# A change to a kernel

A Trainium2 kernel in Tile. Each change is traced through the code before it is run; then its result is given, and at the end why.

## The inputs

From the reference program:

~~~python
D_MODEL = 1024
BATCH = 1
SEQ = 512
DEPTH = 1
HEAD_DIM = 64
A_HEADS = 6
A_BRANCHES = ((128, 1), (512, 4), (2048, 16))
B_HEADS = 4
B_KEY_DIM = 32
B_VAL_DIM = 64
B_GATE_RANK = 16
B_GATE_TAU = 16.0
B_CHUNK = 16
C_HEADS = 6
C_BLOCK = 256
C_TOPK = 3
C_QCHUNK = 16
REL_BUCKETS = 32
REL_MAX_DIST = 2048
D_FF = 4 * D_MODEL
EPS = 1e-6
NEG_INF = -1e30
A_WIDTH = A_HEADS * HEAD_DIM
B_QK = B_HEADS * B_KEY_DIM
B_WIDTH = B_HEADS * B_VAL_DIM
C_WIDTH = C_HEADS * HEAD_DIM
MIX_WIDTH = A_WIDTH + B_WIDTH + C_WIDTH
IN_SIZES = (A_WIDTH, A_WIDTH, A_WIDTH, B_QK, B_QK, B_WIDTH, B_WIDTH, B_GATE_RANK, C_WIDTH, C_WIDTH, C_WIDTH)
IN_WIDTH = sum(IN_SIZES)
kernel_name = "hybrid_dilated_gla_moba_block"
_drawn_inputs = setup_inputs
def setup_inputs(seed: int = 0) -> dict:
    key = jax.random.key(seed)
    ks = jax.random.split(key, 14)
    f32 = jnp.float32
    nrm = lambda k, shape, s: (jax.random.normal(k, shape, f32) * s)
    return {
        "x": nrm(ks[0], (BATCH, SEQ, D_MODEL), 1.0),
        "norm1_w": 1.0 + nrm(ks[1], (DEPTH, D_MODEL), 0.02),
        "w_in": nrm(ks[2], (DEPTH, D_MODEL, IN_WIDTH), D_MODEL ** -0.5),
        "gla_w_a2": nrm(ks[3], (DEPTH, B_GATE_RANK, B_QK), B_GATE_RANK ** -0.5),
        "gla_b_a": nrm(ks[4], (DEPTH, B_QK), 0.1),
        "gla_norm_w": 1.0 + nrm(ks[5], (DEPTH, B_WIDTH), 0.02),
        "w_out": nrm(ks[6], (DEPTH, MIX_WIDTH, D_MODEL), MIX_WIDTH ** -0.5),
        "norm2_w": 1.0 + nrm(ks[7], (DEPTH, D_MODEL), 0.02),
        "w_ff1": nrm(ks[8], (DEPTH, D_MODEL, D_FF), D_MODEL ** -0.5),
        "w_ff2": nrm(ks[9], (DEPTH, D_FF, D_MODEL), D_FF ** -0.5),
        "rel_bias": nrm(ks[10], (REL_BUCKETS, A_HEADS + C_HEADS), 0.2),
        "final_norm_w": 1.0 + nrm(ks[11], (D_MODEL,), 0.02),
    }
def setup_inputs(seed=0):
    import zlib
    import numpy as np
    out = dict(_drawn_inputs(seed))
    spreads = {}
    factors = {'norm1_w': 3.58,
     'gla_b_a': 4.015,
     'gla_norm_w': 8.0,
     'norm2_w': 10.307,
     'final_norm_w': 8.026,
     'rel_bias': 3.944}
    for name, (base, spread) in spreads.items():
        noise = np.random.default_rng([zlib.crc32(name.encode()), seed]).standard_normal(out[name].shape)
        drawn = base * np.exp(spread * noise) if base else spread * noise
        out[name] = __import__('jax').numpy.asarray(drawn.astype(out[name].dtype))
    for name, factor in factors.items():
        out[name] = (out[name] * factor).astype(out[name].dtype)
    return out
~~~

## The kernel

This version passes the check below. Parts that the changes do not touch are left out, as marked.

~~~python
import math
from contextlib import ExitStack
import numpy as np
import concourse.bass as bass
import concourse.tile as tile
from concourse import mybir
from concourse._compat import with_exitstack
F32 = mybir.dt.float32
F32R = mybir.dt.float32r
I32 = mybir.dt.int32
AF = mybir.ActivationFunctionType
OP = mybir.AluOpType
AX = mybir.AxisListType
S = 512
D = 1024
KT = D // 128
NT = S // 128
NB = S // 128
EPS = 1e-6
BIG = 1e30
LEVELS = (64, 32, 16, 8, 4, 2, 1)
KBS = ((2,), (1, 3), (0,))
KO = (3, 4, 0, 1, 2, 5, 6, 7)
TAU = 1.0 / 16.0
LC, LT, LW, LN, WARM = 1.0, 0.5, 1.0, 0.0, 9
BIGS, SLOTS, WPAIRS = 25, 52, 5
NC = 4
PRODUCTS = ((0, "X", True, ((0, 0),)), (1, "Y", True, ((0, 0),)), (3, "Z", True, ((1, 1),)), (5, "Z", False, ((0, 1),)),
            (2, "X", False, ((0, 1),)), (4, "X", False, ((1, 1),)), (6, "X", False, ((1, 0),)))
class Op:
    def __init__(self, eng, method, args, kw):
        self.eng, self.method, self.args, self.kw = eng, method, args, kw
        self.out = args[0]
        outs = [args[0]]
        inner = [a for a in list(args[1:]) + [v for k, v in kw.items() if k != "accum_out"] if isinstance(a, bass.AP)]
        if kw.get("accum_out") is not None:
            outs.append(kw["accum_out"])
        if method == "tensor_tensor_reduce":
            outs.append(inner.pop())
        self.outs = [o.tensor.name for o in outs]
        self.ins = [a.tensor.name for a in inner] + (self.outs if "accum_op" in kw else [])
        n = 1
        for c in args[0].shape[1:]:
            n *= c
        if eng == "tensor":
            wide, long = inner[-1].dtype == F32, max(n, 250) / 2400
            if method != "matmul":
                self.cost = 0.109
            elif wide and inner[-1].shape[0] == 32:
                self.cost = 0.031
            elif wide:
                self.cost = 0.002 + max(n / 600 / (1 + (args[0].shape[0] == 64)), 0.21)
            elif inner[-1].shape[0] == 64:
                self.cost = max(n / 2260, 0.12) / 2
            else:
                self.cost = 0.0135 + long
        elif eng == "scalar":
            few = sum(a.shape[-1] == 1 and n > 4 for a in inner) + ("accum_out" in kw)
            self.cost = 0.09 + n / 1200 + 0.093 * few
        elif eng == "vector":
            many = method in ("tensor_scalar", "tensor_copy") and all(a.space == bass.MemoryType.SB for a in inner)
            rate = 0.52 if many else 6.25 if method == "reciprocal" else 1.04
            if method == "tensor_reduce":
                n = 512
            self.cost = 0.075 + n * rate / 1000
        elif eng == "gpsimd":
            self.cost = 0.15 + n * (0.9 if method == "memset" else 2.1) / 1000
        if method == "dma_start":
            self.cost = 0.9 if "accum_op" in kw else 0.06
            self.rate = 170e3 if "accum_op" in kw else 280e3
            self.size = 4 * n * args[0].shape[0]
class Engine:
    def __init__(self, name):
        self.name = name
    def __getattr__(self, method):
        return lambda *args, **kw: Op(self.name, method, args, kw)
class Any:
    def __init__(self, *ops, late=None):
        self.ops = ops
        self.late = late or {}
PE, ACT, DVE, POOL, SP = (Engine(n) for n in ("tensor", "scalar", "vector", "gpsimd", "sync"))
class Plan:
    LAT = 0.12
    def __init__(self, nc, resources):
        self.nc = nc
        self.clock = dict(tensor=0.0, scalar=0.0, vector=0.0, gpsimd=0.0, sync=0.0, dge=0.0, dma=0.0)
        self.ready = {}
        self.done = {}
        self.free = {k: [0.0] * n for k, n in resources.items()}
        self.streams = []
        self.now = 0.0
    def spawn(self, gen, prio=0):
        self.streams.append(dict(gen=gen, prio=prio, item=None, at=self.now, sent=None, n=len(self.streams)))
    def fire(self, key, t=None):
        self.done[key] = self.now if t is None else t
    def give(self, res):
        self.free[res].append(self.now)
    def start(self, op, at):
        return max([self.clock[op.eng], at] + [self.ready.get(n, 0.0) for n in op.ins])
    def issue(self, op, at):
        getattr(getattr(self.nc, op.eng), op.method)(*op.args, **op.kw)
        t = self.start(op, at)
        self.clock[op.eng] = end = t + op.cost
        if op.method == "dma_start":
            if "accum_op" in op.kw:
                self.clock["dma"] = max(self.clock["dma"], end + 1.0) + op.size / op.rate
            else:
                self.clock["dge"] = max(self.clock["dge"], t) + 0.47
                self.clock["dma"] = max(self.clock["dma"], self.clock["dge"] + 0.65) + op.size / op.rate
            end = self.clock["dma"] + 0.9
        for n in op.outs:
            self.ready[n] = max(self.ready.get(n, 0.0), end + self.LAT)
        return end
    def best(self, st):
        def end(o):
            return self.start(o, st["at"]) + o.cost + st["item"].late.get(o.eng, 0.0)
        return min(st["item"].ops, key=end) if isinstance(st["item"], Any) else st["item"]
    def run(self):
        while self.streams:
            cand, moved = None, False
            for st in list(self.streams):
                while True:
                    if st["item"] is None:
                        try:
                            moved = True
                            self.now = st["sent"] if st["sent"] is not None else st["at"]
                            st["item"] = st["gen"].send(st["sent"])
                        except StopIteration:
                            self.streams.remove(st)
                            break
                    it = st["item"]
                    if isinstance(it, tuple):
                        kind, key = it
                        if kind == "prio":
                            st["prio"] = key
                        elif kind == "wait":
                            if key not in self.done:
                                break
                            st["at"] = max(st["at"], self.done[key])
                        else:
                            if not self.free[key]:
                                break
                            t = min(self.free[key])
                            self.free[key].remove(t)
                            st["at"] = max(st["at"], t)
                        st["sent"], st["item"] = st["at"], None
                        continue
                    o = self.best(st)
                    first = o[0] if isinstance(o, list) else o
                    t = max(self.start(x, st["at"]) for x in (o if isinstance(o, list) else [o]))
                    if cand is None or (t, st["prio"], st["n"]) < cand[:3]:
                        cand = (t, st["prio"], st["n"], st, o)
                    break
            if cand is None:
                if moved:
                    continue
                if self.streams:
                    raise RuntimeError("streams wait for ever")
                return
            t, _, _, st, o = cand
            end = 0.0
            for x in o if isinstance(o, list) else [o]:
                end = max(end, self.issue(x, t))
            st["item"], st["sent"] = None, end
@with_exitstack
def hybrid_block_kernel(ctx: ExitStack, tc: tile.TileContext, xT_d, x_d, w0_d, wv_d, wqk_d, wo_d, w1_d, w2_d,
                        nw_d, ba_d, wa2_d, gw_d, fw_d, rb_d, oh_d, cst_d, lm_d, out_d):
    nc = tc.nc
    consts = ctx.enter_context(tc.tile_pool(name="consts", bufs=1))
    wp = ctx.enter_context(tc.tile_pool(name="wp", bufs=BIGS))
    sp = ctx.enter_context(tc.tile_pool(name="sp", bufs=1))
    dr = ctx.enter_context(tc.tile_pool(name="dr", bufs=1, space=bass.MemoryType.DRAM))
    ps = ctx.enter_context(tc.tile_pool(name="ps", bufs=2, space=bass.MemoryType.PSUM))
    ctx.enter_context(tc.manual_schedule())
    BANKS = dict(mm=2, s=2, pt=2, o=1, g=1)
    plan = Plan(nc, dict(BANKS, raw=3, w=WPAIRS, big=BIGS, raw2=3, part=5, lev=4, cnt=1))
    spawn, fire, give = plan.spawn, plan.fire, plan.give
    late = dict(copy=LC, tt=LT)
    def slot(name, dt=F32, shape=(128, 512)):
        return sp.tile(list(shape), dt, name=name, tag="slot", bufs=SLOTS)
    def big(name, dt=F32, shape=(128, 1024)):
        return wp.tile(list(shape), dt, name=name, tag="big", bufs=BIGS)
    def small(name, shape):
        return sp.tile(list(shape), F32, name=name, tag="small_" + "_".join(map(str, shape)), bufs=16 if shape[1] <= 2 else 3)
    def bank(tag, name):
        return ps.tile([128, 512], F32, name=name, tag=tag, bufs=BANKS[tag])
    def f32(ap):
        return ap.bitcast(F32)
    def copy(out, src):
        return Any(ACT.activation(out, src, AF.Copy), DVE.tensor_copy(out, src), late=dict(vector=late["copy"]))
    def tt(out, a, b, op, dve=None):
        return Any(DVE.tensor_tensor(out, a, b, op=op), POOL.tensor_tensor(out, a, b, op=op),
                   late=dict(vector=late["tt"] if dve is None else dve))
    nw = consts.tile([128, 2, KT], F32)
    hsel = consts.tile([128, 4], F32)
    bav = consts.tile([128, 1], F32)
    ones = consts.tile([128, 128], F32)
    eps = consts.tile([128, 1], F32)
    rstd = consts.tile([128, NT], F32)
    nrstd = consts.tile([128, NT], F32)
    cst, smask, misc = slot("cst"), slot("smask"), slot("misc")
    ident, flip, bmask = cst[:, 0:128], cst[:, 128:256], cst[:, 256:512]
    rb, wa2, gw = misc[:, 0:128], misc[:, 128:256], misc[:, 256:512]
    lmask = slot("lmask", I32, (128, len(LEVELS), 64))
    oneh = [slot("oneh", shape=(128, 320)) for _ in range(2)]
    alT = slot("alT", shape=(128, 512))
    xT = [slot("xT") for _ in range(KT)]
    tab = dr.tile([12, 640], F32, name="tab")
    R, Rn8, ssx = slot("R"), slot("Rn8"), slot("ssx")
    xh = [slot("xh", F32R) for _ in range(KT)]
    xl = [slot("xl", F32R) for _ in range(KT)]
    w0 = []
    pieces = []
    loaded = {}
    raws = {}
    def piece(key, src, n=1024):
        pieces.append((key, src, n))
    def fetch():
        for key, src, n in pieces:
            if key[0] == "x":
                yield SP.dma_start(xT[key[1]], src)
                fire(("x", key[1]))
                continue
            if key[0] == "x3":
                x3[key[1:]] = slot("x3")
                yield SP.dma_start(x3[key[1:]], src)
                continue
            yield ("take", "raw")
            yield ("take", "big")
            raw = raws[key] = big("wraw")
            yield SP.dma_start(raw[:, :n], src)
            fire(("raw", key))
    def parts(key, src, n=1024):
        yield ("take", "w")
        yield ("take", "big")
        yield ("take", "big")
        hi = big("wh", F32R)
        lo = big("wl", F32R)
        loaded[key] = (hi, lo)
        yield (DVE.tensor_copy(hi[:, :n], src[:, :n]) if key == ("0", 0) else ACT.activation(hi[:, :n], src[:, :n], AF.Copy))
        fire(("wh", key))
        yield DVE.tensor_tensor(lo[:, :n], src[:, :n], f32(hi[:, :n]), op=OP.subtract)
        fire(("w", key))
    def give_w():
        give("w")
        give("big")
        give("big")
    def cut():
        for key, src, n in pieces:
            if key[0] in ("x", "x3"):
                continue
            yield ("wait", ("raw", key))
            yield from parts(key, raws.pop(key), n)
            give("raw")
            give("big")
    units = [(i, c) for c in range(NC) for i in (1, 2)]
    quads = {}
    B = {}
    def quad_d(u, q, ip):
        return (w1_d if u[0] == 1 else w2_d)[u[1], q[0], q[1], ip]
    def fetch_ff():
        for u in units:
            for ip in range(2):
                spawn(sums_ff(u, ip), 0.5 if u == units[0] else 4)
            for n, q in loads[0 if u == units[0] else u[0]]:
                for ip in range(2):
                    yield ("take", "raw2")
                    yield ("take", "big")
                    quads[u, n, ip] = t = big("wraw")
                    yield SP.dma_start(t, quad_d(u, q, ip))
                    fire(("quad", u, n, ip))
    def give_raw():
        give("big")
        give("raw2")
    def sums_ff(u, ip):
        def plus(t, q):
            yield POOL.dma_start(t, quad_d(u, q, ip), accum_op=OP.add)
        def add(a, b):
            yield DVE.tensor_tensor(a, a, b, op=OP.add)
        def made(n, t):
            B[u, n, ip] = t
            fire(("B", u, n, ip))
        def done(n):
            yield ("wait", ("cut", u, n, ip))
        def loaded_(n):
            yield ("wait", ("quad", u, n, ip))
            return quads[u, n, ip]
        t = yield from loaded_(0)
        made(0, t)
        made(1, (yield from loaded_(1)))
        if u == units[0]:
            give_after(u, 0, ip)
            t = yield from loaded_(3)
            yield from plus(t, (0, 1))
            made(3, t)
            made(5, (yield from loaded_(5)))
            give_after(u, 5, ip)
            b12 = yield from loaded_(4)
            yield from plus(b12, (1, 1))
            made(4, b12)
            yield from done(3)
            yield from plus(t, (1, 1))
            made(2, t)
        else:
            b12 = None
            if u[0] == 1:
                b12 = yield from loaded_(4)
            b22 = yield from loaded_(5)
            made(5, b22)
            yield from done(0)
            yield from (add(t, b12) if b12 else plus(t, (0, 1)))
            made(3, t)
            yield from done(3)
            yield from plus(t, (1, 1))
            made(2, t)
            if b12:
                yield from add(b12, b22)
                made(4, b12)
                give_after(u, 5, ip)
            else:
                yield from done(5)
                yield from plus(b22, (0, 1))
                made(4, b22)
        yield from done(2)
        yield from plus(t, (1, 0))
        made(6, t)
    loads = {0: ((0, (0, 0)), (1, (1, 0)), (3, (0, 0)), (5, (1, 1)), (4, (0, 1))),
             1: ((0, (0, 0)), (1, (1, 0)), (4, (0, 1)), (5, (1, 1))),
             2: ((0, (0, 0)), (1, (1, 0)), (5, (1, 1)))}
    def give_after(u, n, ip):
        def stream():
            yield ("wait", ("cut", u, n, ip))
            give_raw()
        spawn(stream(), 0)
    def cut_ff():
        for u in units:
            for o, (n, *_) in enumerate(PRODUCTS):
                if u == units[0] or u == units[1]:
                    yield ("prio", 0.5 if u == units[0] else 3)
                if u == units[-1]:
                    if o == 0:
                        for _ in range(3):
                            give("w")
                    yield ("prio", 1.5 + o)
                for ip in range(2):
                    yield ("wait", ("B", u, n, ip))
                    yield from parts((u, n, ip), B[u, n, ip])
                    fire(("cut", u, n, ip))
                    if n in (1, 4, 6):
                        give_raw()
    def scaled_x(k):
        yield ("wait", ("x", k))
        yield ACT.activation(xh[k], xT[k], AF.Copy, scale=nw[:, 0, k:k + 1])
        fire(("xh", k))
        if k == 0:
            yield ("wait", ("wh", ("0", 0)))
        yield DVE.scalar_tensor_tensor(xl[k], xT[k], nw[:, 0, k:k + 1], f32(xh[k]), op0=OP.mult, op1=OP.subtract)
        fire(("xl", k))
        sq = ssx if k == 0 else slot("sq")
        if k:
            yield ("wait", ("ssx", k - 1))
        yield ACT.activation(sq, xT[k], AF.Square)
        if k:
            yield DVE.tensor_tensor(ssx, ssx, sq, op=OP.add)
        fire(("ssx", k))
    def newton(y, m, t):
        yield DVE.tensor_tensor(t, y, y, op=OP.mult)
        yield DVE.scalar_tensor_tensor(t, t, -0.5, m, op0=OP.mult, op1=OP.mult)
        yield DVE.scalar_tensor_tensor(y, t, 1.5, y, op0=OP.add, op1=OP.mult)
    def rsqrt(y, m, t):
        yield ACT.activation(y, m, AF.Ln)
        yield ACT.activation(y, y, AF.Exp, scale=-0.5)
        yield from newton(y, m, t)
    def load_small():
        yield ("wait", ("xh", 1))
        for t, d in ((cst, cst_d[:, 0:512]), (smask, cst_d[:, 512:1024]), (hsel, cst_d[:, 1024:1028]), (rb[:34, :12], rb_d),
                     (bav, ba_d), (wa2[:16], wa2_d)):
            yield POOL.dma_start(t, d)
        for i in range(2):
            yield POOL.dma_start(oneh[i][:34], oh_d[:, i * 320:(i + 1) * 320])
        fire("consts")
        spawn(bias_table(oneh), 1)
        yield POOL.dma_start(lmask, lm_d)
        yield POOL.dma_start(gw, bass.AP(tensor=gw_d.tensor, offset=gw_d.offset, ap=[[0, 128], [1, 256]]))
    def row_scale():
# ... lines 386 to 389 left out
        yield [PE.matmul(rsp[:, 2 * t:2 * t + 2], ssx[:, t * 128:(t + 1) * 128], ones[:, :2], start=True, stop=True)
               for t in range(NT)]
        ss = small("ss", (128, NT))
        yield DVE.tensor_scalar(ss[:, :, None], rsp[:, :2 * NT].rearrange("p (t c) -> p t c", c=2)[:, :, :1], 1.0 / D, EPS,
                                op0=OP.mult, op1=OP.add)
        give("mm")
        yield ("wait", "consts")
        tmp = small("tmp4", (128, NT))
        yield from rsqrt(rstd, ss, tmp)
        yield DVE.tensor_scalar(nrstd, rstd, -1.0, None, op0=OP.mult)
        fire("rstd")
        diag = slot("diag")
        for t in range(NT):
            yield DVE.tensor_scalar(diag[:, t * 128:(t + 1) * 128], ident, rstd[:, t:t + 1], None, op0=OP.mult)
        yield ("wait", "first")
        yield ("take", "mm")
        rps = bank("mm", "rps")
        yield PE.matmul(rps, ones, diag, start=True, stop=True)
# ... lines 408 to 413 left out
    def bias_table(oneh):
        yield ("wait", "first")
        for i in range(2):
            yield ("take", "mm")
            vt = bank("mm", "vt")
            yield PE.matmul(vt[:, :320], rb, oneh[i], start=True, stop=True)
            vals = slot("vals", shape=(12, 320))
            yield DVE.tensor_copy(vals, vt[:12, :320])
            give("mm")
            yield POOL.dma_start(tab[:, i * 320:(i + 1) * 320], vals)
        fire("tab")
# ... lines 425 to 427 left out
    G = []
    mh, ml = [None] * 8, [None] * 8
    def mix_out(k, src, res=None):
        mh[k] = slot("mh", F32R)
        ml[k] = slot("ml", F32R)
        yield ACT.activation(mh[k], src, AF.Copy)
        yield DVE.tensor_tensor(ml[k], src, f32(mh[k]), op=OP.subtract)
        if res:
            give(res)
        fire(("mix", k))
# ... lines 438 to 442 left out
    def first():
        for k in range(KT):
# ... lines 445 to 447 left out
            for i, (xx, ww) in enumerate(((xh[k], wh), (xl[k], wh), (xh[k], wl))):
                if i:
                    yield ("wait", (("xl", k), ("w", ("0", k)))[i - 1])
                kw = dict(start=(k == 0 and i == 0), stop=(k == KT - 1 and i == 2))
                yield ([PE.matmul(acc_v[t][:, :272], xx[:, t * 128:(t + 1) * 128], ww[:, :272], **kw) for t in range(NT)]
                       + [PE.matmul(acc_q, ww[:, 272:400], xx, **kw), PE.matmul(acc_k, ww[:, 400:528], xx, **kw)])
            give_w()
# ... lines 455 to 457 left out
    def gla():
        yield ("wait", "first")
        yield ("wait", "rstd")
        yield ("wait", "consts")
        alr = small("alr", (128, NT, 16))
        for t in range(NT):
            yield DVE.tensor_scalar(alr[:, t, :], acc_v[t][:, 256:272], rstd[:, t:t + 1], None, op0=OP.mult)
        for t in range(NT):
            yield ACT.activation(vB[t // 2][:, t % 2, :], acc_v[t][:, :256], AF.Copy, scale=rstd[:, t:t + 1])
            give(("s", "s", "o", "g")[t])
        yield ("take", "g")
        alps = bank("g", "alps")
        yield [PE.transpose(alps[:16, t * 128:(t + 1) * 128], alr[:, t, :], ident) for t in range(NT)]
        yield DVE.tensor_copy(alT[:16], alps[:16, :])
        give("g")
        yield ("take", "o")
        zps = bank("o", "zps")
        yield PE.matmul(zps, wa2, alT, start=True, stop=True)
        ab = slot("ab")
        la = slot("la")
        yield ACT.activation(ab, zps, AF.Abs, bias=bav)
        yield DVE.tensor_scalar(la, zps, bav, 0.0, op0=OP.add, op1=OP.min)
# ... lines 480 to 482 left out
        yield DVE.tensor_tensor(kB, acc_k, R, op=OP.mult)
# ... lines 484 to 487 left out
        yield ACT.activation(ab, ab, AF.Exp, scale=-1.0)
        yield ACT.activation(ab, ab, AF.Ln, bias=1.0)
        yield DVE.tensor_tensor(la, la, ab, op=OP.subtract)
        b = slot("b")
        yield DVE.tensor_tensor_scan(b, smask, la, 0.0, op0=OP.mult, op1=OP.add)
# ... lines 493 to 532 left out
        for n in range(NB):
# ... lines 534 to 553 left out
            yield [PE.matmul(op_[:, h * 64:(h + 1) * 64], attn[h][:, n, :], vb[:, h * 64:(h + 1) * 64],
                             start=(h == 0), stop=(n == 0 and h == 3), skip_group_check=True) for h in range(4)]
            if n:
                yield PE.matmul(op_[:, :256], eq[:, n * 128:(n + 1) * 128], sold, start=False, stop=True, skip_group_check=True)
# ... lines 558 to 571 left out
        for f in range(2):
# ... lines 573 to 575 left out
            yield [PE.transpose(yp[:, t * 128:(t + 1) * 128], oB[t // 2][:, t % 2, f * 128:(f + 1) * 128], ident)
                   for t in range(NT)]
            spawn(mix_out(3 + f, yp, r), 1)
    def levels(b, kB, qB, lev):
# ... lines 580 to 598 left out
        yield ACT.activation(ek, ek, AF.Exp, scale=TAU)
        yield DVE.tensor_tensor(ek, kB, ek, op=OP.mult)
# ... lines 601 to 603 left out
        yield ACT.activation(eq, b, AF.Exp, scale=TAU)
        yield DVE.tensor_tensor(eq, qB, eq, op=OP.mult)
        qk = slot("qk")
        yield DVE.tensor_tensor(qk, qB, kB, op=OP.mult)
# ... lines 608 to 622 left out
    def attention():
        yield ("wait", "tab")
        yield ("wait", "attn")
        for p in range(6):
# ... lines 627 to 632 left out
            P = []
# ... lines 634 to 636 left out
            for qbs in ((3,), (2, 0), (1,)):
# ... lines 638 to 653 left out
                for qb in qbs:
                    for e in range(2):
                        spawn(softmax(P[e][qb], sps[e][:, at[qb]], nb[e][:, 384 - 128 * qb:512], (p, e, qb), qb == qbs[-1]), 1)
            give("big")
            give("big")
            if p == 4:
                give("w")
# ... lines 661 to 682 left out
    def values():
        for ps_ in ((0, 1), (2, 3), (4,), (5,)):
            for p in ps_:
                yield ("wait", ("v", p // 3, NT - 1))
                for kbs in KBS:
                    for e in range(2):
# ... lines 689 to 709 left out
    def softmax(P, s, nb, key, last):
        mn, z, rz = (small(x, (128, 1)) for x in ("mn", "z", "rz"))
        yield DVE.tensor_tensor_reduce(P, s, nb, 1.0, 3e38, OP.add, OP.min, mn)
        if last:
            give("s")
        yield ACT.activation(P, P, AF.Exp, bias=mn, scale=-1.0, accum_out=z)
        yield DVE.reciprocal(rz, z)
        yield Any(DVE.tensor_scalar(P, P, rz, None, op0=OP.mult), ACT.activation(P, P, AF.Copy, scale=rz),
                  late=dict(vector=LN))
        fire(key)
    def turned(pt, n, off, kbs, key):
        th = slot("th")
        yield Any(ACT.activation(th[:, :n], pt[:, :n], AF.Copy), DVE.tensor_copy(th[:, :n], pt[:, :n]),
                  late=dict(vector=late["copy"]))
        give("pt")
        st["th", *key, kbs] = (th, off)
        fire(("th", *key, kbs))
    def dense(acc, w, ah, al, first, last, ks=range(8), cols=slice(0, 512), k0=0):
        wh, wl = w
        ks = list(ks)
        for i, k in enumerate(ks):
            w_ = slice((k0 + i) * 128, (k0 + i + 1) * 128)
            yield [PE.matmul(acc, ww[:, w_], xx[:, cols], start=(first and i + j == 0),
                             stop=(last and i == len(ks) - 1 and j == 2))
                   for j, (ww, xx) in enumerate(((wh, ah[k]), (wh, al[k]), (wl, ah[k])))]
    def v_out(g, t, acc):
# ... lines 736 to 743 left out
        yield DVE.tensor_scalar(sg, rg, 80.0, None, op0=OP.min)
        yield DVE.tensor_tensor(rg, rg, gw[:, cs], op=OP.mult)
        if g and t % 2:
            spawn(gate(t // 2), 2)
    def v_proj(g):
# ... lines 749 to 751 left out
        for c in range(4):
            yield ("wait", ("w", ("v", g, c)))
            hl.append(loaded.pop(("v", g, c)))
        for t in range(NT):
            yield ("take", "mm")
            acc = bank("mm", "vps")
            ts = slice(t * 128, (t + 1) * 128)
            for k in range(KT):
                wh, wl = hl[k // 2]
                w_ = slice((k % 2) * 512, (k % 2) * 512 + 512)
                yield [PE.matmul(acc, xx[:, ts], ww[:, w_], start=(k + j == 0), stop=(k == 7 and j == 2))
                       for j, (xx, ww) in enumerate(((xh[k], wh), (xl[k], wh), (xh[k], wl)))]
                if t == NT - 1 and k % 2:
                    give_w()
            if t == 0:
# ... lines 767 to 769 left out
    def q_out(p, acc):
# ... lines 771 to 775 left out
        give("mm")
        yield ("take", "big")
        q2 = big("q2", F32R, (128, 2, 512))
        st[p] = [(q2[:, 0], q2[:, 1])]
        yield copy(q2[:, 0], tq)
        yield DVE.tensor_tensor(q2[:, 1], tq, f32(q2[:, 0]), op=OP.subtract)
        fire(("q", p))
    def k_out(p, acc):
        tk = slot("tk")
        yield DVE.tensor_tensor(tk, acc, R, op=OP.mult)
        give("mm")
        yield ("take", "big")
        k2 = big("k2", F32R, (128, 2, 512))
        yield copy(k2[:, 0], tk)
        yield DVE.tensor_tensor(k2[:, 1], tk, f32(k2[:, 0]), op=OP.subtract)
        yield ("wait", ("q", p))
        st[p].append((k2[:, 0], k2[:, 1]))
        fire(("qk", p))
    def qk_proj(p):
        for i, out in enumerate((q_out, k_out)):
            yield ("wait", ("w", ("qk", p, i)))
            yield ("take", "mm")
            acc = bank("mm", "qkps")
            yield from dense(acc, loaded.pop(("qk", p, i)), xh, xl, True, True)
            give_w()
            spawn(out(p, acc), 0.5)
    gates = []
    def gate(i):
        sg, rg = gates[i]
        y, d = (slot(x, shape=(128, 2, 256)) for x in ("y", "d"))
        yield ACT.activation(sg, sg, AF.Exp)
        yield ACT.activation(y, sg, AF.Ln, bias=1.0)
        yield ACT.activation(y, y, AF.Exp, scale=-1.0)
        yield DVE.scalar_tensor_tensor(d, sg, 1.0, y, op0=OP.add, op1=OP.mult)
        yield DVE.scalar_tensor_tensor(d, d, -2.0, y, op0=OP.add, op1=OP.mult)
        yield DVE.tensor_tensor(rg, d, rg, op=OP.mult)
        G.append(rg.rearrange("p t c -> p (t c)"))
        if i:
            fire("G")
    x3 = {}
    yf, Y = {}, {}
    def new(name, dt=F32):
        return slot(name, dt, (128, 2, 256))
    ssq = {}
    def square_sum(t, half):
        q = small("ssq", (128, 1))
        yield ACT.activation(slot("junk"), x3[t, half], AF.Square, accum_out=q)
        if t in ssq:
            yield DVE.scalar_tensor_tensor(ssq[t], q, 1.0 / D, ssq[t], op0=OP.mult, op1=OP.add)
            fire(("ssq", t))
        else:
            ssq[t] = small("m", (128, 1))
            yield DVE.tensor_scalar(ssq[t], q, 1.0 / D, EPS, op0=OP.mult, op1=OP.add)
    def inv_rms(t):
        yield ("wait", ("ssq", t))
        plan.done.pop(("ssq", t))
        m = ssq.pop(t)
        y, tmp = (small(x, (128, 1)) for x in ("y", "tmp"))
        yield from rsqrt(y, m, tmp)
        st["inv", t] = y
    def x2_out(t, half, acc, r):
        yield DVE.tensor_tensor(x3[t, half], acc, x3[t, half], op=OP.add)
        give(r)
        yield from square_sum(t, half)
        if half:
            yield from inv_rms(t)
            y = st.pop(("inv", t))
            for hf in range(2):
                spawn(y_out(t, hf, y), 1)
    def y_out(t, half, y):
        y0 = slot("y0")
        yield Any(DVE.tensor_scalar(y0, x3[t, half], y, None, op0=OP.mult), ACT.activation(y0, x3[t, half], AF.Copy, scale=y))
        yield ("take", "pt")
        pt = bank("pt", "yps")
        yield [PE.transpose(pt[:, i * 128:(i + 1) * 128], y0[:, i * 128:(i + 1) * 128], ident) for i in range(4)]
        ts = slice(t % 2 * 128, t % 2 * 128 + 128)
        ks = range(half * 4, half * 4 + 4)
        src = [pt[:, i * 128:(i + 1) * 128] for i in range(4)]
        if t % 2 == 0:
            yf[half, t // 2] = [new("yf") for _ in range(2)]
        else:
            yield ("wait", ("yf", t - 1, half))
        for i, k in enumerate(ks):
            out, scale = yf[half, t // 2][i // 2][:, i % 2, ts], nw[:, 1, k:k + 1]
            yield Any(ACT.activation(out, src[i], AF.Copy, scale=scale), DVE.tensor_scalar(out, src[i], scale, None, op0=OP.mult))
        give("pt")
        fire(("yf", t, half))
    def split(hi, lo, src):
        yield ACT.activation(hi, src, AF.Copy)
        yield DVE.tensor_tensor(lo, src, f32(hi), op=OP.subtract)
    def subtract(a, b, c):
        yield DVE.tensor_tensor(a, b, c, op=OP.subtract)
    def y_parts():
        spare = []
        def parts_of(n, src):
            if n == 6 or n == 4:
                yield ("take", "big")
                pair = [big("yp", F32R, (128, 4, 256))]
                if n == 6:
                    yield ("take", "big")
                    pair.append(big("yp", F32R, (128, 4, 256)))
                pair = [[t[:, 0:2], t[:, 2:4]] for t in pair]
            else:
                pair = [[new("yp", F32R) for _ in range(2)] for _ in range(2)]
            if n == 4:
                pair.append([new("yp", F32R) for _ in range(2)])
            for ip in range(2):
                yield from split(pair[0][ip], pair[1][ip], src[ip])
                Y[n, ip] = pair[0][ip], pair[1][ip]
                fire(("Y", n, ip))
        for half in range(2):
            for t in range(2):
                yield ("wait", ("yf", t, half))
            yield from parts_of(half, yf[half, 0])
        for half in range(2):
            for t in range(2, 4):
                yield ("wait", ("yf", t, half))
        (a11, a12), (a21, a22) = ([yf[half, th] for half in range(2)] for th in range(2))
        s = [new("ys") for _ in range(2)]
        for ip in range(2):
            yield from subtract(s[ip], a21[ip], a22[ip])
        yield from parts_of(3, s)
        for ip in range(2):
            yield from subtract(s[ip], s[ip], a11[ip])
            yield DVE.tensor_tensor(a12[ip], a12[ip], s[ip], op=OP.add)
        yield from parts_of(5, a12)
        yield from parts_of(2, s)
        for ip in range(2):
            yield from subtract(a11[ip], a11[ip], a21[ip])
        yield from parts_of(4, a11)
        yield from parts_of(6, a22)
    def out_proj():
        w = {}
        accs = {}
        def step(t, i, halves=(0, 1)):
            k = KO[i]
            if i not in w:
                yield ("wait", ("w", ("o", i)))
                w[i] = loaded.pop(("o", i))
            yield ("wait", ("mix", k))
            wh, wl = w[i]
            ts = slice(t * 128, (t + 1) * 128)
            for half in halves:
                fs = slice(half * 512, half * 512 + 512)
                yield [PE.matmul(accs[t][half], xx[k][:, ts], ww[:, fs], start=(i + j == 0), stop=(i == 7 and j == 2))
                       for j, (xx, ww) in enumerate(((mh, wh), (ml, wh), (mh, wl)))]
        def take(t):
            r = "mm" if t % 2 == 0 else "s"
            accs[t] = []
            for _ in range(2):
                yield ("take", r)
                accs[t].append(bank(r, "ops"))
        def done(t, halves=(0, 1)):
            for half in halves:
                spawn(x2_out(t, half, accs[t][half], "mm" if t % 2 == 0 else "s"), 1)
        for t in range(2):
            if t:
                yield ("wait", "scores")
            yield from take(t)
            for i in range(7):
                yield from step(t, i)
        for t in range(2):
            yield from step(t, 7)
            done(t)
        spawn(fetch_ff(), 4)
        spawn(cut_ff(), 3)
        spawn(y_parts(), 1)
        for t in range(2, NT):
            yield from take(t)
            for half in range(2):
                for i in range(8):
                    yield from step(t, i, (half,))
                    if t == NT - 1 and half:
                        give("big")
                        give("big")
                        if i < WPAIRS:
                            give("w")
                        if i < 7:
                            give("raw2")
                done(t, (half,))
    hq = {}
    A = {}
    TAGS = {1: dict(X=("mm", "mm"), Y=("pt", "pt"), Z=("s", "s")), 2: dict(X=("o", "g"), Y=("pt", "pt"), Z=("s", "s"))}
    def h_out(c, n, q, bk):
        u = (1, c)
        b_ = {0: "X", 1: "Y", 3: "Z", 5: "Z"}.get(n, "X")
        acc = bk[b_, q]
        if n in (0, 3, 5):
            st["part", c, n, q] = t = new("h")
            yield ACT.activation(t, acc, AF.Copy)
            if n == 5:
                give(TAGS[1]["Z"][q])
            else:
                fire(("read", u, b_, q))
            fire(("part", c, n, q))
            return
        j, tok = {1: (0, 0), 2: (1, 0), 4: (1, 1), 6: (0, 1)}[n]
        if n == 6:
            h = new("h")
            yield ACT.activation(h, acc, AF.Relu)
            give(TAGS[1]["X"][q])
        else:
            m = {1: 0, 2: 5, 4: 3}[n]
            yield ("wait", ("part", c, m, q))
            h = st.pop(("part", c, m, q))
            yield DVE.tensor_tensor(h, h, acc, op=OP.add if n == 1 else OP.subtract)
            if n == 1:
                give(TAGS[1]["Y"][q])
            else:
                fire(("read", u, "X", q))
            yield ACT.activation(h, h, AF.Relu)
        yield Any(ACT.activation(h, h, AF.Square), DVE.tensor_tensor(h, h, h, op=OP.mult), late=dict(vector=1.0))
        hq[c, j, tok, q] = h
        fire(("h", c, j, tok, q))
    def a_parts(c):
        def quad(j, tok):
            out = []
            for ip in range(2):
                yield ("wait", ("h", c, j, tok, ip))
                out.append(hq.pop((c, j, tok, ip)))
            return out
        def parts_of(n, src):
            for ip in range(2):
                yield ("take", "part")
                hi, lo = new("Ah", F32R), new("Al", F32R)
                yield from split(hi, lo, src[ip])
                A[c, n, ip] = (hi, lo)
                fire(("A", c, n, ip))
        def urgent(o):
            if c == NC - 1:
                yield ("prio", 1.4 + o)
        a11 = yield from quad(0, 0)
        yield from parts_of(0, a11)
        yield from urgent(1)
        a12 = yield from quad(1, 0)
        yield from parts_of(1, a12)
        yield from urgent(2)
        a22 = yield from quad(1, 1)
        a21 = yield from quad(0, 1)
        s = [new("s") for _ in range(2)]
        for ip in range(2):
            yield from subtract(s[ip], a21[ip], a22[ip])
        yield from parts_of(3, s)
        yield from urgent(3)
        for ip in range(2):
            yield from subtract(s[ip], s[ip], a11[ip])
            yield DVE.tensor_tensor(a12[ip], a12[ip], s[ip], op=OP.add)
        yield from parts_of(5, a12)
        yield from urgent(4)
        yield from parts_of(2, s)
        yield from urgent(5)
        for ip in range(2):
            yield from subtract(a11[ip], a11[ip], a21[ip])
        yield from parts_of(4, a11)
        yield from urgent(6)
        yield from parts_of(6, a22)
    def add(c, i, q, acc):
        n, b_, _, targets = PRODUCTS[i]
        for blk, half in targets:
            t = 2 * blk + q
            if c == NC - 1 and n != 6:
                yield ("prio", 1.3 + i)
            yield DVE.tensor_tensor(x3[t, half], x3[t, half], acc, op=OP.subtract if half and b_ == "X" else OP.add)
            if c == NC - 1 and not any((blk, half) in p[3] for p in PRODUCTS[i + 1:]):
                spawn(square_sum(t, half), -1 if n == 6 else 0)
                if t in ssq:
                    spawn(final(t, half), -1 if n == 6 else 0)
                else:
                    spawn(weighted(t, half), 9)
        if not any(p[1] == b_ for p in PRODUCTS[i + 1:]):
            give(TAGS[2][b_][q])
        fire(("read", (2, c), b_, q))
    def weighted(t, half):
        yield ("wait", "fw")
        yield ("wait", ("w", ((2, NC - 1), 6, 1)))
        st["xw", t] = xw = slot("xw")
        yield POOL.tensor_tensor(xw, x3[t, half], fw[:, half * 512:half * 512 + 512], op=OP.mult)
        fire(("xw", t))
    def final(t, half):
        yield from inv_rms(t)
        y = st.pop(("inv", t))
        yield ("wait", ("xw", t))
        ts = slice(t * 128, (t + 1) * 128)
        a, b = (slice(h * 512, h * 512 + 512) for h in (half, 1 - half))
        of, xw = slot("of"), st.pop(("xw", t))
        yield DVE.scalar_tensor_tensor(of, x3[t, half], y, fw[:, a], op0=OP.mult, op1=OP.mult)
        yield SP.dma_start(out_d[ts, a], of)
        yield ACT.activation(xw, xw, AF.Copy, scale=y)
        yield SP.dma_start(out_d[ts, b], xw)
    fw = None
    def load_fw():
        nonlocal fw
        yield ("wait", ("cut", (2, NC - 1), 1, 1))
        yield ("take", "big")
        fw = big("fw")
        yield SP.dma_start(fw, bass.AP(tensor=fw_d.tensor, offset=fw_d.offset, ap=[[0, 128], [1, 1024]]))
        fire("fw")
    def ffn():
        def unit(u):
            bk = {}
# ... lines 1076 to 1078 left out
            for o, (n, b_, first_, _) in enumerate(PRODUCTS):
                for q in range(2):
# ... lines 1081 to 1083 left out
                    else:
                        yield ("wait", ("read", u, b_, q))
                        plan.done.pop(("read", u, b_, q))
                    acc = bk[b_, q]
                    for ip in range(2):
# ... lines 1089 to 1092 left out
                        for i in range(2):
                            begin, end = first_ and ip == 0 and i == 0, ip == 1 and i == 1
                            ops = []
                            if layer == 1:
                                for f in range(2):
                                    ws = slice(i * 512 + (2 * q + f) * 128, i * 512 + (2 * q + f) * 128 + 128)
                                    for j, (ww, yy) in enumerate(((wh, ah), (wh, al), (wl, ah))):
                                        ops.append(PE.matmul(acc[:, f * 256:f * 256 + 256], ww[:, ws], yy[:, i],
                                                             start=begin and f + j == 0, stop=end and j == 2, skip_group_check=True))
                            else:
                                ws = slice(i * 512, i * 512 + 512)
                                ts = slice(q * 128, q * 128 + 128)
                                for j, (aa, ww) in enumerate(((ah, wh), (al, wh), (ah, wl))):
                                    ops.append(PE.matmul(acc, aa[:, i, ts], ww[:, ws], start=begin and j == 0, stop=end and j == 2,
                                                         skip_group_check=True))
                            yield ops
                        if q:
                            give_w()
                            if layer == 2:
                                give("part")
                    last = u == units[-1] and n == 6
                    if layer == 1:
                        spawn(h_out(c, n, q, bk), 0)
                    else:
                        spawn(add(c, o, q, acc), -1 if last else 0)
        for u in units:
            if u == units[-1]:
                for _ in range(6):
                    give("part")
            yield from unit(u)
    def main():
        yield from first()
        yield from v_proj(0)
        yield from qk_proj(0)
        yield from qk_proj(1)
        yield from qk_proj(2)
        yield from v_proj(1)
        for p in range(3, 6):
            yield from qk_proj(p)
        yield from out_proj()
        yield from ffn()
# ... lines 1134 to 1149 left out
    for i in range(8):
        piece(("o", i), wo_d[i])
        if i == 7:
            for t in range(NT):
                for half in range(2):
                    piece(("x3", t, half), x_d[t * 128:(t + 1) * 128, half * 512:half * 512 + 512])
# ... lines 1156 to 1174 left out
    spawn(fetch(), 3)
    spawn(cut(), 3)
    for k in range(KT):
        spawn(scaled_x(k), 2)
# ... lines 1179 to 1183 left out
def _bucket(n):
    n = np.maximum(n, 0)
    logv = np.log(np.maximum(n, 1).astype(np.float32) / 16).astype(np.float32) / np.float32(math.log(2048 / 16))
    large = np.minimum(16 + (logv * np.float32(16)).astype(np.int32), 31)
    return np.where(n < 16, n, large)
# ... lines 1189 to 1211 left out
def kernel(x, norm1_w, w_in, gla_w_a2, gla_b_a, gla_norm_w, w_out, norm2_w, w_ff1, w_ff2, rel_bias, final_norm_w):
# ... lines 1213 to 1221 left out
    def kt(w):
        return w.reshape(w.shape[0] // 128, 128, w.shape[1])
# ... lines 1224 to 1226 left out
    def cols(w):
        m = w.shape[1] // 128
        return w.reshape(-1, 128, m, 128).transpose(2, 1, 0, 3)
# ... lines 1230 to 1241 left out
    for name, arr in ins.items():
        arr = np.ascontiguousarray(arr)
        arrays[f"in_{name}"] = arr
        args.append(nc.dram_tensor(f"in_{name}", arr.shape, mybir.dt.from_np(arr.dtype), kind="ExternalInput").ap())
    args.append(nc.dram_tensor("out_0", (512, 1024), F32, kind="ExternalOutput").ap())
# ... lines 1247 to 1251 left out
~~~

## The check

Each version is built for the chip and then run in the instruction-level simulator with its race detector on. The run must end, and the outputs must be finite and agree with the reference within bounds. A version can fail by a data race, a semaphore race, a deadlock, NaN or inf, wrong values, a read of memory that it has not written, or a refusal by the build. The simulator fills memory that was never written with NaN and refuses most reads of bytes that still belong to an earlier tile. Tile gives a tile its slot at its first write; tiles of one tag take their slots in the order in which the code first writes them, while other ready work may be reordered; a deadlock over slots is found when the kernel is built. The race detector takes semaphore waits and drains, with what follows from them, as order. Queue order serves between TensorE's matmuls and transposes, except in the row-tile case below; on another engine it does not order a compute instruction's write after an earlier compute instruction's read, whatever the distance. It also counts as data races, when nothing orders them, two engines on one PSUM bank and 32-partition quadrant, reads included; two matmuls from different row tiles of one tiling mode into one bank and quadrant; and two Pool instructions in which different Q7 cores both read or both write the same 16 partitions, the cores being counted from each operand's start partition. A wait on an engine's compute instruction covers its earlier compute instructions. Most reads of SBUF or PSUM bytes last written under another tensor's name are refused, padding included.

## Change 1, to the kernel above

~~~diff
--- before.py
+++ after.py
@@ -23,8 +23,9 @@
 KO = (3, 4, 0, 1, 2, 5, 6, 7)
 TAU = 1.0 / 16.0
 LC, LT, LW, LN, WARM = 1.0, 0.5, 1.0, 0.0, 9
-BIGS, SLOTS, WPAIRS = 25, 52, 5
+BIGS, SLOTS, WPAIRS = 24, 54, 5
 NC = 4
+LAG = 3
 PRODUCTS = ((0, "X", True, ((0, 0),)), (1, "Y", True, ((0, 0),)), (3, "Z", True, ((1, 1),)), (5, "Z", False, ((0, 1),)),
             (2, "X", False, ((0, 1),)), (4, "X", False, ((1, 1),)), (6, "X", False, ((1, 0),)))
 class Op:
@@ -260,6 +261,9 @@
         return (w1_d if u[0] == 1 else w2_d)[u[1], q[0], q[1], ip]
     def fetch_ff():
         for u in units:
+            if u == units[1]:
+                for ip in range(2):
+                    yield ("wait", ("cut", units[0], 3, ip))
             for ip in range(2):
                 spawn(sums_ff(u, ip), 0.5 if u == units[0] else 4)
             for n, q in loads[0 if u == units[0] else u[0]]:
@@ -940,19 +944,34 @@
         spawn(fetch_ff(), 4)
         spawn(cut_ff(), 3)
         spawn(y_parts(), 1)
-        for t in range(2, NT):
-            yield from take(t)
-            for half in range(2):
-                for i in range(8):
-                    yield from step(t, i, (half,))
-                    if t == NT - 1 and half:
-                        give("big")
-                        give("big")
-                        if i < WPAIRS:
-                            give("w")
-                        if i < 7:
-                            give("raw2")
-                done(t, (half,))
+        def let_go(i):
+            give("big")
+            give("big")
+            give("raw2")
+            if i < WPAIRS:
+                give("w")
+        yield from take(2)
+        for j in range(6 + LAG):
+            if j == LAG:
+                yield from take(3)
+            if j < 6:
+                yield from step(2, j)
+            if j == 6:
+                for half in range(2):
+                    for i in (6, 7):
+                        yield from step(2, i, (half,))
+                    done(2, (half,))
+            if j >= LAG:
+                yield from step(3, j - LAG)
+                let_go(j - LAG)
+        for half in range(2):
+            for i in (6, 7):
+                yield from step(3, i, (half,))
+                if half and i < 7:
+                    let_go(i)
+            done(3, (half,))
+        give("big")
+        give("big")
     hq = {}
     A = {}
     TAGS = {1: dict(X=("mm", "mm"), Y=("pt", "pt"), Z=("s", "s")), 2: dict(X=("o", "g"), Y=("pt", "pt"), Z=("s", "s"))}
~~~

### Trace

1. The hunks.
- Constants: `BIGS` 25 to 24 (pool `wp`, tag "big", [128,1024] fp32, 4 KiB per partition), `SLOTS` 52 to 54 (tag "slot", 2 KiB per partition), new `LAG = 3`. `plan` starts with `big=BIGS` tokens.
- `fetch_ff`: before `units[1]`, it waits for `("cut", units[0], 3, ip)`, ip = 0, 1.
- `out_proj`: token tiles 2 and 3 are interleaved with lag 3. Banks "mm" (t=2) and "s" (t=3) are touched. The gives of "big", "w" and "raw2" move into `let_go`.

2. SBUF total. Before: 25·4096 + 52·2048 = 102400 + 106496 = 208896 bytes. After: 24·4096 + 54·2048 = 98304 + 110592 = 208896 bytes. No other tile changes size, so the footprint is the same to the byte.

3. Does every (t, i, half) run once, in order?
- j=0,1,2: `step(2, j)`, both halves.
- j=3: `take(3)`, `step(2,3)`, `step(3,0)`, `let_go(0)`.
- j=5: `step(2,5)`, `step(3,2)`, `let_go(2)`.
- j=6: t=2, half 0, i=6,7, `done(2,(0,))`; then the same for half 1; then `step(3,3)`, `let_go(3)`.
- j=8, the last: `step(3,5)`, `let_go(5)`.
- Tail: t=3, half 0, i=6,7, done; half 1, i=6, `let_go(6)`, i=7, done.

Each `accs[t][half]` gets i=0..7 ascending. `start=(i + j == 0)` falls on the first matmul and `stop=(i == 7 and j == 2)` on the last. `x2_out` is spawned after the stop matmul of its half has been issued.

4. Can one group's start clear another's bits? The Trainium skill, PSUM — Partial Sum Buffer, states that a first matmul clears the bits of its whole bank on the quadrants it writes. Each accumulator is its own `bank(r, "ops")`, [128,512] fp32, a full bank. The four open groups sit in four live tiles, two "mm" and two "s". `take(2)` needs both "mm" tokens, given in `x2_out(0, ·)` by `give(r)` after `DVE.tensor_tensor(x3[t, half], acc, ...)` is issued. `take(3)` needs both "s" tokens from `x2_out(1, ·)`. Both were spawned by `done(t)` before the new code and wait on nothing it produces. The readers of the old tile are therefore emitted before the new tile's first write, and Tile's release orders the two.

5. Token counts. Old: "big" 16, "w" 5, "raw2" 7. New: `let_go(0..6)` gives 14 "big", 7 "raw2" and 5 "w" (i=0..4), and the two trailing gives bring "big" to 16. The totals agree. With `raw2=3` at start, raw2 reaches 10.

6. Is a "big" token given before the last read of its pair is emitted? Pair `w[i]` is last read by t=3. For i=0..5, `step(3, i)` emits both halves, and `let_go(i)` follows it; t=2 read `w[i]` three trips earlier or at j=6. `w[6]` is last read in half 1, i=6, directly before `let_go(6)`. `w[7]` is released after the loop. No `big()` tile can thus be written into a slot whose reader comes later in program order, which is what could form a slot cycle at build.

7. Does 24 suffice before the FFN? All eight `("o", i)` pairs are live from t=0 to t=3: 16 slots. Cutting the eighth needs 14 + 1 raw + 2 = 17. `fetch` holds at most 3 raws (`raw=3`). In attention, `q2` and `k2` take 2 per p, and `give("big")` twice follows each p. The "w" tokens bound the pairs; eight pairs with `WPAIRS = 5` need three extra gives, one printed at `if p == 4`, the others in left-out lines of attention. At worst, 16 weight slots + 3 raws leaves 5 for q/k pairs, and those come back without needing a further "big" token in the printed lines.

8. FFN unit 0 with 24 tokens. While the 16 are held, 8 remain, and `raw2=3` caps loads at three: (0,0), (0,1), (1,0). The lines seen leave no "w" free until `let_go(0)`. Afterwards `fetch_ff` loads 10 quads and then, new, stops until cut 3. Held: 10 raws at most, `y_parts` 1 (n=4) + 2 (n=6) = 3, pairs ≤ 5·2 = 10. The sum is 23 ≤ 24, so `parts` always gets both of its slots.

9. Can the new wait be met? `cut_ff` runs n = 0, 1, 3 first and fires `("cut", u, n, ip)` after each `parts`. `("B", u0, 3, ip)` comes from `sums_ff(u0, ip)`, spawned before the wait, needing only quad 3, loaded in unit 0's list. `plan.done` pops only "ssq" and "read" keys, so the key persists. Six pairs against five "w" tokens: the sixth waits for `give_w()` in `ffn` product 0, q=1. That needs Y parts of n=0, built from `new()` slots, and PSUM tokens returned by `x2_out`. None depends on `units[1]`.

10. Steady state: can `fetch_ff` starve `parts`? Raws are capped at 10 by raw2, Y holds 3, which leaves 11. Five pairs need 10. So 10 + 3 + 10 = 23, plus `fw` in the last unit = 24. There `give("w")` three times raises "w" to 8, but unit (2,3) loads only 6 quads and no unit follows. Raws of earlier units are returned once their cuts are done, so 24 − 6 − 3 − 1 = 14 slots, or 7 pairs, remain; a blocked `parts` is freed by `give_w()` on a complete pair. Can raw2 deadlock? Loads run in unit order, a unit needs at most 10, and each unit returns what it took: unit (1,c) takes 8 and gives 6 + 2; unit (2,c) takes 6 and gives 6; unit 0 takes 10 and gives 6 + 4.

11. Tag "slot" has no plan token. Earlier `let_go` and later `done(2, ·)` shift the emission order of `x3`, `yf`, `yp`, `mh`, `ml`. Live near the FFN start: x3 8, mh/ml 16 until t=3 ends, yf up to 8, yp 8 for n=0,1, then 2 ys and further yp only after `("yf", 3, half)`, when mh/ml are dead. About 40 plus constants and short-lived tiles, against 54. The peak in gla and attention lies in left-out lines and gains two slots; one fewer "big" may reorder emission there.

12. Accumulating DMAs. `plus(t, q)` lines and their `done(n)` waits are unchanged; `sums_ff(units[1])` merely starts later. Tile tracks `t`'s accesses, and the planner counts `t` as written and read by name. No wait was removed with the old loop: `step` keeps its waits on `("w", ("o", i))` and `("mix", k)`.

13. Weighing. Arithmetic and accumulation order per bank are the same, space is equal, and token totals balance. The riskiest new access is the overwrite of `w[i]`'s slots after the early `let_go(i)`, closed by `yield from step(3, j - LAG)` standing before it. The remaining risk is a build-time deadlock over "slot" or "big" under the new emission order, which the counts 23 and 24 ≤ 24 do not show. The version should pass.

Verdict before the run: it passes the check (chance of passing: 82 in 100).

### Result

The version passed the check. It also gave the right result on a Trainium2 chip.

## Why change 1 passed

A near version deadlocked:

~~~text
DeadlockException: Deadlock detected!
Tile P1_1844 (needed by I-1928, InstCustomDveAnt from kernel.py::101) is waiting for a slot of tag 'slot' of pool 'sp' (bufs=46); all of that tag's slots are held by P0_1840, P0_1843, P1_1841, R_94, Rn8_95, cst_78, mh_1457, mh_1459, ml_1458, ml_1460, nb_1545, nb_1547, oB0_891, oB1_892, rg_431, th_1592, th_1594, th_1609, th_1611, th_1625, th_1631, tq_1884, v_1521, v_1618, v_1672, v_1714, v_531, v_642, v_735, v_827, xh_100, xh_101, xh_102, xh_103, xh_104, xh_97, xh_98, xh_99, xl_105, xl_106, xl_107, xl_108, xl_109, xl_110, xl_111, xl_112.
[cut]
~~~

From that version to this one:

~~~diff
--- before.py
+++ after.py
@@ -24,6 +24,7 @@
 TAU = 1.0 / 16.0
 LC, LT, LW, LN, WARM = 1.0, 0.5, 1.0, 0.0, 9
-BIGS, SLOTS, WPAIRS = 28, 46, 5
+BIGS, SLOTS, WPAIRS = 24, 54, 5
 NC = 4
+LAG = 3
 PRODUCTS = ((0, "X", True, ((0, 0),)), (1, "Y", True, ((0, 0),)), (3, "Z", True, ((1, 1),)), (5, "Z", False, ((0, 1),)),
             (2, "X", False, ((0, 1),)), (4, "X", False, ((1, 1),)), (6, "X", False, ((1, 0),)))
@@ -261,4 +262,7 @@
     def fetch_ff():
         for u in units:
+            if u == units[1]:
+                for ip in range(2):
+                    yield ("wait", ("cut", units[0], 3, ip))
             for ip in range(2):
                 spawn(sums_ff(u, ip), 0.5 if u == units[0] else 4)
@@ -941,17 +945,32 @@
         spawn(cut_ff(), 3)
         spawn(y_parts(), 1)
-        for t in range(2, NT):
-            yield from take(t)
-            for half in range(2):
-                for i in range(8):
-                    yield from step(t, i, (half,))
-                    if t == NT - 1 and half:
-                        give("big")
-                        give("big")
-                        if i < WPAIRS:
-                            give("w")
-                        if i < 7:
-                            give("raw2")
-                done(t, (half,))
+        def let_go(i):
+            give("big")
+            give("big")
+            give("raw2")
+            if i < WPAIRS:
+                give("w")
+        yield from take(2)
+        for j in range(6 + LAG):
+            if j == LAG:
+                yield from take(3)
+            if j < 6:
+                yield from step(2, j)
+            if j == 6:
+                for half in range(2):
+                    for i in (6, 7):
+                        yield from step(2, i, (half,))
+                    done(2, (half,))
+            if j >= LAG:
+                yield from step(3, j - LAG)
+                let_go(j - LAG)
+        for half in range(2):
+            for i in (6, 7):
+                yield from step(3, i, (half,))
+                if half and i < 7:
+                    let_go(i)
+            done(3, (half,))
+        give("big")
+        give("big")
     hq = {}
     A = {}
~~~

The change moves SBUF between two tags at equal size: 25·4096 + 52·2048 = 24·4096 + 54·2048 = 208896 bytes. The tags are guarded differently. `big()` tiles follow `yield ("take", "big")`, and `plan` starts with `big=BIGS` tokens, so a smaller `BIGS` delays emission. The tag "slot" has no token of its own (in the printed lines "part" limits only the `Ah`/`Al` tiles); only `bufs=SLOTS` bounds its total.

The deciding rule comes from the message: a tile whose tag has every slot held waits at its first write, and if no holder can be released first, the build deadlocks. The near version has `BIGS, SLOTS, WPAIRS = 28, 46, 5`, also 208896 bytes (114688 + 94208). There `P1_1844` waits, likely at the `tensor_tensor_reduce` in `softmax`, and the message lists 46 holders: 16 `xh`/`xl`, 8 `v`, 6 `th`, 4 `mh`/`ml`, 3 `P`, 2 `nb`, 2 `oB`, and `R`, `Rn8`, `cst`, `rg`, `tq`. This is attention, before `out_proj`. The same `slot()` calls stand in the passing kernel, which passes with 52 slots and `BIGS` 25 (`BIGS` also shifts the emission order, and no run varies `SLOTS` alone); `BIGS, SLOTS, WPAIRS = 24, 54, 5` raises that to 54. The least sufficient count is not run.

The riskiest new access, reuse of the slots of `w[i]`, is closed by `yield from step(3, j - LAG)` standing before `let_go(j - LAG)`. The chip run also gave the right result.

The trace in hindsight. Steps 6 and 11 decided it: gives follow the last read of each pair, and the untokened tag "slot" gains two. Step 6 has one alternative that never applies: "three trips earlier or at j=6" for i=0..5; t=2 reads these only at j=i, always three trips earlier, and j=6 covers i=6,7. Step 9's "needing only quad 3" is false: `sums_ff` waits for quads 0 and 1 before `loaded_(3)`; all three are in unit 0's list, so the conclusion stands. Steps 7, 8 and 11 rested on left-out lines: the extra "w" gives, the free "w" count before `let_go(0)`, and the attention peak. Step 11 estimated the FFN-start peak; the near version shows that at 46 "slot" runs out in attention, before `out_proj`, so it does not test the reordered lines. The pass settles step 13's doubt: no build deadlock on either tag at 24 and 54.

To carry over. When a change trades buffers between pool tags at equal SBUF size, check which tag has no token in the kernel's own planner and count its live tiles at the busiest phase. When gives move earlier, check that each follows the last emitted read of the tile it frees.
